# A change to a kernel

A Trainium2 kernel in raw Bass. Each change is traced through the code before it is run; then its result is given, and at the end why.

## The inputs

From the reference program:

~~~python
D_MODEL = 2048
BATCH = 1
SEQ = 512
DEPTH = 1
GRID_W = 64
CTX_LEN = 256
DIFF_HEADS = 8
DIFF_HALF = 64
DIFF_VDIM = 2 * DIFF_HALF
DIFF_W = DIFF_HEADS * DIFF_VDIM
MLSTM_HEADS = 8
MLSTM_DHEAD = 128
ML_W = MLSTM_HEADS * MLSTM_DHEAD
MLSTM_CONV = 5
MLSTM_CHUNK = 64
N_GATES = 4
MIX_W = DIFF_W + ML_W
IN_SPLITS = (DIFF_W, 2 * DIFF_W, 3 * DIFF_W, 3 * DIFF_W + 2 * ML_W,
             3 * DIFF_W + 3 * ML_W, 3 * DIFF_W + 4 * ML_W)
IN_COLS = 3 * DIFF_W + 4 * ML_W + N_GATES * MLSTM_HEADS
Q_BLOCK = 128
ROPE_BASE = 10000.0
PEER_HEADS = 8
PEER_NKEYS = 128
PEER_EXPERTS = PEER_NKEYS * PEER_NKEYS
PEER_DQ = 256
PEER_TOPK = 16
PEER_TOKEN_BLOCK = 128
DEEPNORM_ALPHA = (2.0 * DEPTH) ** 0.25
DEEPNORM_BETA = (8.0 * DEPTH) ** -0.25
LN_EPS = 1e-5
RMS_EPS = 1e-6
kernel_name = 'hybrid_diffattn_mlstm_peer_dit'
_drawn_inputs = setup_inputs
def setup_inputs(seed: int = 0) -> dict:
    key = jax.random.key(seed)
    ks = jax.random.split(key, 26)
    f32 = jnp.float32
    D, L, H = D_MODEL, DEPTH, MLSTM_HEADS
    def nrm(k, shape, s):
        return s * jax.random.normal(k, shape, f32)
    fgate_bias = jnp.linspace(3.0, 6.0, H, dtype=f32)
    gate_b = jnp.stack([nrm(ks[10], (L, H), 0.1),
                        fgate_bias + nrm(ks[11], (L, H), 0.1),
                        nrm(ks[12], (L, H), 0.1),
                        fgate_bias + nrm(ks[13], (L, H), 0.1)], axis=1)
    return {
        'x': nrm(ks[0], (BATCH, SEQ, D), 1.0),
        'c': nrm(ks[1], (BATCH, D), 1.0),
        'ctx': nrm(ks[2], (BATCH, CTX_LEN, D), 1.0),
        'c_ctx': nrm(ks[3], (D,), 1.0),
        'w_ada': nrm(ks[4], (L, D, 6 * D), 0.5 * D ** -0.5),
        'b_ada': nrm(ks[5], (L, 6 * D), 0.02),
        'w_in': nrm(ks[6], (L, D, IN_COLS), D ** -0.5),
        'conv_w': nrm(ks[7], (L, MLSTM_CONV, 2 * ML_W), MLSTM_CONV ** -0.5),
        'conv_b': nrm(ks[8], (L, 2 * ML_W), 0.02),
        'gate_b': gate_b,
        'diff_lambda': nrm(ks[9], (L, 4, DIFF_HALF), 0.1),
        'diff_norm_g': 1.0 + nrm(ks[14], (L, DIFF_VDIM), 0.02),
        'mlstm_norm_g': 1.0 + nrm(ks[15], (L, MLSTM_DHEAD), 0.02),
        'w_out': nrm(ks[16], (L, MIX_W, D), DEEPNORM_BETA * MIX_W ** -0.5),
        'ln1_g': 1.0 + nrm(ks[17], (L, D), 0.02),
        'ln1_b': nrm(ks[18], (L, D), 0.02),
        'ln2_g': 1.0 + nrm(ks[19], (L, D), 0.02),
        'ln2_b': nrm(ks[20], (L, D), 0.02),
        'peer_wq': nrm(ks[21], (L, D, PEER_HEADS * PEER_DQ), D ** -0.5),
        'peer_keys': nrm(ks[22], (L, 2, PEER_HEADS, PEER_NKEYS, PEER_DQ // 2), (PEER_DQ // 2) ** -0.5),
        'peer_u': nrm(ks[23], (L, PEER_EXPERTS, D), D ** -0.5),
        'peer_v': nrm(ks[24], (L, PEER_EXPERTS, D), DEEPNORM_BETA * (PEER_HEADS * PEER_TOPK) ** -0.5),
    }
def setup_inputs(seed=0):
    import zlib
    import numpy as np
    out = dict(_drawn_inputs(seed))
    spreads = {}
    factors = {'ctx': 3.04,
     'b_ada': 5.445,
     'conv_w': 3.541,
     'conv_b': 8.0,
     'diff_lambda': 8.0,
     'diff_norm_g': 8.0,
     'mlstm_norm_g': 8.0,
     'ln1_g': 2.82,
     'ln1_b': 2.84,
     'ln2_g': 2.919,
     'ln2_b': 2.871,
     'peer_wq': 7.441,
     'peer_keys': 7.458,
     'peer_u': 8.0,
     'peer_v': 7.443}
    for name, (base, spread) in spreads.items():
        noise = np.random.default_rng([zlib.crc32(name.encode()), seed]).standard_normal(out[name].shape)
        drawn = base * np.exp(spread * noise) if base else spread * noise
        out[name] = jnp.asarray(drawn.astype(out[name].dtype))
    for name, factor in factors.items():
        out[name] = (out[name] * factor).astype(out[name].dtype)
    return out
~~~

## The kernel

This version passes the check below. Parts that the changes do not touch are left out, as marked.

~~~python
import numpy as np
from contextlib import ExitStack
import concourse.bass as bass
from concourse import mybir
P = 128
D = 2048
KT = D // P
SEQ, CTX = 512, 256
T = SEQ + CTX
LT, CT = SEQ // P, CTX // P
H = 8
HD = 128
HALF = 64
NGATES = 4
CONV = 5
PAD = CONV // 2
GRID_W = 64
TOPK = 16
# ... lines 19 to 24 left out
CHUNK = 512
# ... lines 26 to 32 stand in the diff
WBUF = 4
QUARTERS = H * NPROJ * 4
NEG = -3.0e38
DT = 3
# ... lines 37 to 41 left out
GC = 16
# ... lines 43 to 49 stand in the diff
    with ExitStack() as top:
        def sb(name, shape, dt=f32, ctx=top):
            return ctx.enter_context(nc.sbuf_tensor(name, shape, dt))
        at = {}
        def sb_at(name, shape, dt=f32, ctx=top):
            at[name] = -(-nc.sbuf_base // 32) * 32
            return sb(name, shape, dt, ctx)
        def over(name, under, shape, dt=f32, skip=0):
            return nc.alloc_sbuf_tensor_at(name, shape, dt, offset=at[under] + skip)
# ... lines 59 to 73 stand in the diff
        colv = sb("colv", [P, 20, H], ctx=phase_a)
        m0b = sb("m0b", [P, 2, H], ctx=phase_a)
        Mrow = sb("Mrow", [H, 2, SEQ], ctx=phase_a)
        s_small = sem("small_loaded")
# ... lines 78 to 100 left out
        R = over("R", "hH", [P, SH_CHUNKS * CHUNK], skip=2 * KT * CHUNK * 4 + KT * P * 4)
        s_hh = sem("inputs_high")
        with b1:
# ... lines 104 to 114 left out
            with nc.Block() as block:
# ... lines 116 to 122 stand in the diff
                    sp.dma_start(lam4[:].rearrange("p a d -> p (a d)"), lamv.partition_broadcast(P)).then_inc(s_small, 16)
                    sp.dma_start(wg[:], wgate.rearrange("(k p) g -> p k g", p=P)).then_inc(s_small, 16)
                    wv = wada.rearrange("(k p) n -> p k n", p=P)
                    sp.dma_start(wr[:, 0, :, :], wv[:, :, 0:CHUNK]).then_inc(s_wa[0], 16)
                    sp.dma_start(wr[:, 1, :, :], wv[:, :, CHUNK:2 * CHUNK]).then_inc(s_wa[1], 16)
                    sp.dma_start(hT[:, :, 0:SEQ], xT.rearrange("(k p) t -> p k t", p=P)).then_inc(s_x, 16)
                    sp.dma_start(hT[:, :, SEQ:T], cxT.rearrange("(k p) t -> p k t", p=P)).then_inc(s_x, 16)
                    wv4 = wada.rearrange("(k p) (n c) -> p k n c", p=P, c=CHUNK)
                    with sp.Fori(1, SH_CHUNKS // 2) as n:
                        for j in range(2):
                            sp.wait_ge(s_ada_pe, 2 * n + j - 1)
                            sp.dma_start(wr[:, j, :, :], wv4[:, :, 2 * n + j, :]).then_inc(s_wa[j], 16)
# ... lines 135 to 138 left out
                def _(act):
# ... lines 140 to 210 left out
        s_tab = sem("tables_loaded")
        pe_qtr, act_evac, pool_w = sem("proj_quarters_summed"), sem("proj_kept"), sem("proj_weights_split")
        ml_stored, at_stored = sem("ml_out_stored"), sem("at_out_stored")
        dve_conv, act_silu = sem("conv_done"), sem("conv_silu_done")
# ... lines 215 to 222 left out
        act_exp, dve_w, pe_t = sem("scores_exp"), sem("weights"), sem("weights_turned")
# ... lines 224 to 238 stand in the diff
            rawc = sb("rawc", [P, CTX + 2 * PAD], ctx=phase_a)
# ... lines 240 to 243 left out
            vaug = sb("vaug", [P, LT + CT, HD + 2], ctx=phase_a)
            kw = sb("kw", [P, 2, CT, HD], ctx=phase_a)
            onesH = sb("onesH", [H, P], ctx=phase_a)
            C0 = sb("C0", [P, 2, HD + 1], ctx=phase_a)
# ... lines 248 to 254 stand in the diff
            gE = over("gE", "G", [H, 2, T], skip=24 * T)
            ones8 = over("ones8", "G", [H, T], skip=32 * T)
# ... lines 257 to 276 left out
            nm = sb("nm", [P, 2], ctx=phase_a)
# ... lines 278 to 283 stand in the diff
            TILE = {k: i for i, k in enumerate(MLK + DFK)}
# ... lines 285 to 290 stand in the diff
                    for g, dst in enumerate((gI[:, 0, :], gF[:, 0, :], gI[:, 1, :], gF[:, 1, :])):
                        sp.dma_start(dst, gts_dram[g * H:(g + 1) * H, :]).then_inc(s_gate_mv, 16)
                    sp.dma_start(rp[:].rearrange("p a t -> p (a t)"), rope).then_inc(s_tab, 16)
                    sp.dma_start(cw[:].rearrange("p a t -> p (a t)"), convw).then_inc(s_tab, 16)
                    sp.dma_start(cb[:], convb).then_inc(s_tab, 16)
                    for b in range(WBUF):
                        sp.dma_start(WR[:, b, :, :], wseq[b]).then_inc(w_loaded[b], 16)
                    def weights(r):
# ... lines 299 to 310 stand in the diff
                    def half(h, kind, j):
                        tile = TILE[kind]
# ... lines 313 to 317 left out
                        for q in (2 * j, 2 * j + 1):
                            pe.wait_ge(pool_w, 4 * NPROJ * h + 4 * tile + q + 1)
# ... lines 320 to 351 left out
                    def st(h, t):
# ... lines 353 to 357 left out
                    def nsum(h, t):
# ... lines 359 to 365 left out
                        bank = 5 if t % 2 == 0 else 3
# ... lines 367 to 373 stand in the diff
                        pe.wait_ge(dve_hn, h + 1)
# ... lines 375 to 396 left out
                    def turn(h, q):
                        pe.wait_ge(dve_w, 4 * h + q + 1)
                        if q == 0:
                            pe.wait_ge(act_v, h + 1)
                        else:
                            pe.wait_ge(dve_pn, 4 * h + q)
                        for t in range(LT + CT):
                            last = pe.transpose(PS[:, 6 + t // 4, (t % 4) * P:(t % 4 + 1) * P], Wt[:, t * P:(t + 1) * P], ident)
                        last.then_inc(pe_t, 1)
                    def pv(h, q):
                        pe.wait_ge(act_wt, 4 * h + q + 1)
                        for t in range(LT + CT):
                            last = pe.matmul(PS[:, 7, 256:384], WT[:, t, :], V[:, t, :], start=(t == 0), stop=(t == LT + CT - 1))
                        last.then_inc(pe_p, 1)
                    def outT(h):
                        pe.wait_ge(dve_an, h + 1)
# ... lines 413 to 418 stand in the diff
                        half(h, "dv", 0); nsum(h, 0); nsum(h, 1); half(h, "dv", 1); nsum(h, 2); nsum(h, 3)
                        m5(h)
                    def stage_b(h, proj):
                        g = h + 1
                        if proj: half(g, "mq", 0)
# ... lines 424 to 429 stand in the diff
                        pv(h, 0)
                        if proj: half(g, "mv", 0)
                        turn(h, 1); scores(h, 2)
                        if proj: half(g, "mv", 1)
                        pv(h, 1)
# ... lines 435 to 441 stand in the diff
                        half(0, kind, 1)
# ... lines 443 to 458 left out
                def _(act):
# ... lines 460 to 525 left out
                    def exps(h, q):
                        act.wait_ge(dve_max, 4 * h + q + 1)
                        for a in range(2):
                            act.activation(E[:, a, 0:SEQ], PS[:, 3 + a, :], ACT.Exp, scale=HALF ** -0.5, bias=nm[:, a:a + 1],
                                           accum_out=Z[:, 0, a:a + 1])
                            last = act.activation(E[:, a, SEQ:T], PS[:, 5, a * CTX:(a + 1) * CTX], ACT.Exp, scale=HALF ** -0.5,
                                                  bias=nm[:, a:a + 1], accum_out=Z[:, 1, a:a + 1])
# ... lines 533 to 539 left out
                    def stage_b(h, proj):
# ... lines 541 to 550 left out
                        if proj: keep_mv(g)
                        keep_wt(h, 2)
# ... lines 553 to 558 stand in the diff
                    act.activation(gE[:], gE[:], ACT.Exp, scale=-1.0)
                    act.drain()
                    act.activation(gE[:], gE[:], ACT.Ln, bias=1.0).then_inc(s_lf1, 1)
# ... lines 562 to 573 left out
                def _(pool):
# ... lines 575 to 609 left out
                def _(dve):
# ... lines 611 to 623 left out
                    def ctx_keys(h):
                        dve.tensor_scalar(Mh[:].rearrange("p d t -> p (d t)"), Mrow[:].rearrange("p d t -> p (d t)"),
                                          ident[0:H, bass.ds(h, 1)], None, ALU.mult)
                        dve.wait_ge(pe_m1, h + 1)
                        dve.tensor_copy(vaug[:, LT:LT + CT, 0:HD], PS[:, 7, 0:CTX].rearrange("p (t c) -> p t c", c=HD))
                        for d in range(2):
                            for t in range(CT):
                                last = dve.tensor_scalar(kw[:, d, t, :], PS[:, 7, (2 + t) * P:(3 + t) * P],
                                                         colv[:, 16 + d * CT + t, bass.ds(h, 1)], HD ** -0.5, ALU.mult, ALU.mult)
                        last.then_inc(dve_m1, 1)
                    def decayed_queries(h):
                        dve.wait_ge(act_g, h + 1)
                        for d in range(2):
                            last = dve.tensor_tensor(G[:, d, :], G[:, d, :], mq[:], ALU.mult)
                        last.then_inc(dve_qg, 1)
                    def decayed_scores(h, t):
                        dve.wait_ge(pool_d, 4 * h + t + 1)
# ... lines 641 to 647 stand in the diff
                        dve.scalar_tensor_tensor(sqd[:], src, 1.0, src, ALU.mult, ALU.mult, accum_out=o)
# ... lines 649 to 651 left out
                    def divide(h, t):
# ... lines 653 to 689 left out
                    def maxima(h, q):
                        dve.wait_ge(pe_s, 4 * h + q + 1)
                        dve.tensor_reduce(mx[:, 0:2], PS[:, 3:5, :], AX.X, ALU.max)
                        dve.tensor_reduce(mx[:, 2:4], PS[:, 5, :].rearrange("p (a c) -> p a c", a=2), AX.X, ALU.max)
                        dve.drain()
                        dve.tensor_tensor(nm[:], mx[:, 0:2], mx[:, 2:4], ALU.max)
                        dve.drain()
                        dve.tensor_scalar(nm[:], nm[:], -HALF ** -0.5, None, ALU.mult).then_inc(dve_max, 1)
                    def weights(h, q):
                        dve.wait_ge(act_exp, 4 * h + q + 1)
                        dve.tensor_tensor(rz[:], Z[:, 0, :], Z[:, 1, :], ALU.add)
                        dve.drain()
                        dve.reciprocal(rz[:], rz[:])
                        dve.drain()
                        dve.tensor_tensor(rz[:, 1:2], rz[:, 1:2], neglam[:], ALU.mult)
                        if q:
                            dve.wait_ge(pe_t, 4 * h + q)
                        dve.tensor_scalar(Wt[:], E[:, 0, :], rz[:, 0:1], None, ALU.mult)
                        dve.drain()
                        dve.scalar_tensor_tensor(Wt[:], E[:, 1, :], rz[:, 1:2], Wt[:], ALU.mult, ALU.add).then_inc(dve_w, 1)
                    def keep_att(h, q):
                        dve.wait_ge(pe_p, 4 * h + q + 1)
                        dve.tensor_copy(on[:, q, :], PS[:, 7, 256:384]).then_inc(dve_pn, 1)
                        dve.drain()
                        squares(ss[:, 1, q:q + 1], on[:, q, :])
                    def att_norm(h):
# ... lines 716 to 718 left out
                        dve.tensor_tensor(on[:], on[:], ss[:, 1, :].unsqueeze(2).to_broadcast([P, LT, HD]), ALU.mult).then_inc(dve_an, 1)
# ... lines 720 to 750 stand in the diff
                    dve.wait_ge(s_tab, 49)
# ... lines 752 to 791 left out
                    stage_b(H - 1, False)
        sb_at("ring_place", [P, 2, KT, CHUNK])
        assert at["ring_place"] == at["hH"]
        mixT = sb_at("mixT", [P, KT, SEQ])
        x1 = sb_at("x1", [P, LT, D])
        x1_dram = nc.dram_tensor("x1_dram", (SEQ, D), f32, kind="Internal").ap()
        vecs = sb_at("vecs", [P, 4, D])
# ... lines 799 to 816 stand in the diff
# ... lines 817 to 827 left out
        def row_stats(dve, tiles, sem_stat, sem_std, n):
            for t in tiles:
                dve.bn_aggr(mv2[:, t, :], st6[:, t, :, :].rearrange("p a b -> p (a b)"))
            ts = slice(tiles[0], tiles[-1] + 1)
            var = mv2[:, ts, 1:2].rearrange("p a b -> p (a b)")
            mean = mv2[:, ts, 0:1].rearrange("p a b -> p (a b)")
            dve.drain()
            dve.tensor_scalar(rsd[:, ts], var, LN_EPS, None, ALU.add).then_inc(sem_stat, 1)
            dve.wait_ge(sem_std, n)
            dve.reciprocal(rsd[:, ts], rsd[:, ts])
            dve.drain()
            return dve.scalar_tensor_tensor(nmr[:, ts], mean, -1.0, rsd[:, ts], ALU.mult, ALU.mult)
# ... lines 840 to 871 left out
        def dense_gelu(act, n):
            act.wait_ge(s_pa, GROUP * n + GROUP)
# ... lines 874 to 880 stand in the diff
            mixL = over("mixL", "mixT", [P, KT, SEQ], f32r)
# ... lines 882 to 888 stand in the diff
            pairT = over("pairT", "kys", [P, 3, DTOK], skip=4 * GROUP * DTOK)
            h2T = ring[:, 0, :, :]
# ... lines 891 to 917 left out
            keys2 = over("keys2", "kys", [P, 2, GC], skip=4 * GROUP * DTOK + 12 * DTOK)
            yg = carve(0, [P, LT, CHUNK], src=kys[:].rearrange("p a k -> p (a k)"))
# ... lines 920 to 948 stand in the diff
                        if t == 0:
                            sp.dma_start(kys[:].rearrange("p a k -> p (a k)"), keysT).then_inc(s_keys, 16)
                    for j in range(2):
                        sp.dma_start(wqb[:, j, :, :], wq[j]).then_inc(s_wq[j], 16)
                    with sp.Fori(1, PH) as n:
                        for j in range(2):
                            sp.wait_ge(s_qpe, 2 * n + j - 1)
                            sp.dma_start(wqb[:, j, :, :], wq[2 * n + j]).then_inc(s_wq[j], 16)
# ... lines 957 to 970 left out
                    for s in range(2):
# ... lines 972 to 990 stand in the diff
                                    tok, dst = slice(t * P, (t + 1) * P), PS[:, 4 * j + t, :]
                                    for i in range(OUK):
# ... lines 993 to 996 left out
                                last.then_inc(s_ope, 1)
# ... lines 998 to 1091 left out
                def _(act):
# ... lines 1093 to 1101 stand in the diff
                    with act.Fori(1, OUT_CHUNKS) as c:
                        for u in range(OUNITS):
                            out_high(c, u)
                    act.wait_ge(s_stat, 1)
                    act.activation(rsd[:], rsd[:], ACT.Sqrt).then_inc(s_std, 1)
                    def normalise(t):
                        act.activation(x1[:, t, :], x1[:, t, :], ACT.Identity, scale=rsd[:, t:t + 1], bias=nmr[:, t:t + 1]).then_inc(s_z, 1)
                    act.wait_ge(s_nmr, 1)
# ... lines 1110 to 1144 left out
                    with act.Fori(0, GROUNDS) as r:
                        for s in range(2):
                            act.wait_ge(s_gst[s], 16 * r + 1)
                            for c in range(2):
                                for b in range(2):
                                    act.wait_ge(s_gpe, 8 * r + 4 * s + 2 * c + b + 5)
                                    t0 = GC * c + 8 * b
                                    act.activation(GS[:, s, :, t0:t0 + 8], PS[:, 2 + 2 * b:4 + 2 * b, :].rearrange("p a (t i) -> p i (a t)", i=NKEYS),
                                                   ACT.Copy).then_inc(s_gev, 1)
                @block.vector
                def _(dve):
# ... lines 1156 to 1160 left out
                    for _ in range(2):
# ... lines 1162 to 1178 stand in the diff
                    dve.drain()
# ... lines 1180 to 1182 left out
                    with dve.Fori(0, OUT_CHUNKS // 2) as n:
                        for j in range(2):
                            c = 2 * n + j
                            dve.wait_ge(s_ope, OUNITS * c + OUNITS)
# ... lines 1187 to 1271 left out
        s_vh, s_vl = sem("v_high_parts"), sem("v_low_parts")
# ... lines 1273 to 1280 stand in the diff
            Vb = sb("Vb", [P, GROUP, D], ctx=b4)
# ... lines 1282 to 1294 left out
            with nc.Block() as block:
                @block.sync
                def _(sp):
# ... lines 1298 to 1301 left out
                    def turn(n, more):
                        if more:
                            for j in range(GROUP):
                                sp.wait_ge(s_pa, GROUP * n + j + GROUP + 1)
                                u_block(sp, n + 2, j)
                        sp.wait_ge(s_m, n + 1)
                        g_block(n + 1)
                        for c in range(OUT_CHUNKS):
                            sp.wait_ge(s_po, NOUT * n + DT * (c + 1))
                            v_chunk(sp, n + 1, c)
# ... lines 1312 to 1344 left out
                    def turn(n, i, more):
                        v_rows(n, i, 0); v_rows(n, i, 1)
                        if more:
                            stage_in(n + 1, 1 - i)
                            u_rows(n + 1, 1 - i, 0); u_rows(n + 1, 1 - i, 1)
# ... lines 1350 to 1380 left out
                def _(act):
# ... lines 1382 to 1384 left out
                    def turn(n, more, last=False):
                        for c in range(OUT_CHUNKS):
                            v_high(n, c)
                        if more:
                            u_high(act, n + 2, 0)
                        act.wait_ge(s_act, n + 1)
                        act.activation(dots[:], dots[:], ACT.Gelu).then_inc(s_dgelu, 1)
                        if not last:
                            act.wait_ge(s_m, n + 1)
                            dense_gelu(act, n + 1)
                        if more:
                            u_high(act, n + 2, 1)
                    with act.Fori(0, NG - 2) as n:
# ... lines 1398 to 1407 stand in the diff
                        dve.wait_ge(s_vh, OUT_CHUNKS * n + c + 1)
# ... lines 1409 to 1418 left out
                    def add(n, o):
                        part = x1[:, o % DT, chunk[o // DT]]
# ... lines 1421 to 1456 left out
                    with dve.Fori(0, NG - 2) as n:
                        turn(n, True)
# ... lines 1459 to 1465 stand in the diff
                    for t in range(LT):
# ... lines 1467 to 1470 left out
                        dve.drain()
# ... lines 1472 to 1478 stand in the diff
def constants():
    turn = np.zeros((P, P), np.float32)
# ... lines 1481 to 1486 left out
    iota = np.tile(np.arange(P, dtype=np.float32), (P, 1))
# ... lines 1488 to 1493 left out
    return np.concatenate([np.eye(P, dtype=np.float32), turn, iota], 1), rope
def kernel(x, c, ctx, c_ctx, w_ada, b_ada, w_in, conv_w, conv_b, gate_b, diff_lambda, diff_norm_g,
# ... lines 1496 to 1498 left out
    con = np.ascontiguousarray
    w_in = np.asarray(w_in)[0]
    b_ada = np.asarray(b_ada)[0]
    w = w_in[:, :NPROJ * H * HD].reshape(4, QK, P, NPROJ, H, HD)[:, :, :, [3, 4, 5, 6, 0, 1, 2]]
    consts, rope = constants()
# ... lines 1504 to 1510 stand in the diff
        "convb": con(np.asarray(conv_b)[0].reshape(2 * H, HD).T),
# ... lines 1512 to 1527 left out
~~~

## The check

Each version is built for the chip and then run in the instruction-level simulator with its race detector on. The run must end, and the outputs must be finite and agree with the reference within bounds. A version can fail by a data race, a semaphore race, a deadlock, NaN or inf, wrong values, a read of memory that it has not written, or a refusal by the build. The simulator fills memory that was never written with NaN and refuses most reads of bytes that still belong to an earlier tile.

## Change 1, to the kernel above

~~~diff
--- before.py
+++ after.py
@@ -26,7 +26,8 @@
 SH_CHUNKS = 2 * D // CHUNK
 OUK = 2
 OUNITS = KT // OUK
-REST_CHUNKS = 4 * D // CHUNK
+REST = 4 * D // CHUNK
+PIECES = 2 * KT
 OUT_CHUNKS = D // CHUNK
 NPROJ = 7
 QK = KT // 4
@@ -43,7 +44,7 @@
 GCHUNKS = DTOK // GT
 GROUNDS = GCHUNKS // 2
 assert (LT - DT) * NEXP == NG * GROUP
-def program(nc, xT, x, cxT, ccol, wada, bcol, brow, wseq, wgate, gbias, convw, convb, lamv, gcol,
+def program(nc, xT, x, cxT, ccol, wada, bcol, bcolr, wseq, wgate, gbias, convw, convb, lamv, gcol,
             wout, lnv, wq, keysT, peer_u, peer_v, peer_ut, consts, rope, out):
     f32, f32r, u32 = mybir.dt.float32, mybir.dt.float32r, mybir.dt.uint32
     ALU, ACT, AX = mybir.AluOpType, mybir.ActivationFunctionType, mybir.AxisListType
@@ -59,15 +60,15 @@
         def sem(name):
             return top.enter_context(nc.semaphore(name))
         PS = top.enter_context(nc.psum_tensor("PS", [P, 8, 512], f32))
-        cst = sb("cst", [P, 3 * P])
-        ident, rotm, iota = cst[:, 0:P], cst[:, P:2 * P], cst[:, 2 * P:3 * P]
-        iota16 = iota[:, 0:TOPK]
+        cst = sb("cst", [P, 2 * P])
+        ident, rotm = cst[:, 0:P], cst[:, P:2 * P]
         gates_dram = nc.dram_tensor("gates_dram", (GCHUNKS, P, NKEYS * GT), f32, kind="Internal").ap()
         s_passed = sem("gpsimd_waits_passed")
         silc = sb("silc", [P, 2, KT])
         neglam = sb("neglam", [P, 1])
         gains = sb("gains", [P, 2])
         mix_dram = nc.dram_tensor("mix_dram", (D, SEQ), f32, kind="Internal").ap()
+        vec_dram = nc.dram_tensor("vec_dram", (4, D), f32, kind="Internal").ap()
         phase_a = ExitStack()
         hH = sb_at("hH", [P, KT, T], f32r, ctx=phase_a)
         hL = sb("hL", [P, KT, T], f32r, ctx=phase_a)
@@ -116,7 +117,7 @@
                 @block.sync
                 def _(sp):
                     sp.dma_start(cc[:].rearrange("p a k -> p (a k)"), ccol).then_inc(s_small, 16)
-                    sp.dma_start(cst[:], consts).then_inc(s_small, 16)
+                    sp.dma_start(cst[:], consts[:, 0:2 * P]).then_inc(s_small, 16)
                     sp.dma_start(bc[:], bcol).then_inc(s_small, 16)
                     sp.dma_start(gb[:], gbias).then_inc(s_small, 16)
                     sp.dma_start(gains[:], gcol).then_inc(s_small, 16)
@@ -224,15 +225,25 @@
         act_wt, pe_p, dve_pn = sem("weights_kept"), sem("values_summed"), sem("attention_kept")
         dve_as, act_as, dve_an = sem("at_squares"), sem("at_rms"), sem("at_normed")
         pe_o, dve_dout = sem("at_out_turned"), sem("at_out_kept")
+        s_aw = [sem("ada_piece_loaded0"), sem("ada_piece_loaded1")]
+        s_aused, s_asum, s_akept = sem("ada_pieces_added"), sem("ada_columns_summed"), sem("ada_columns_kept")
+        s_acols, s_apT, s_arow = sem("ada_columns_ready"), sem("ada_columns_turned"), sem("ada_rows_kept_and_stored")
+        s_mix = [sem("mixer_output_loaded0"), sem("mixer_output_loaded1")]
+        s_o = [sem(f"out_unit_loaded{i}") for i in range(4)]
         ring = over("ring", "hH", [P, 2, KT, CHUNK])
-        s_wb = [sem("chunk_loaded0"), sem("chunk_loaded1")]
+        ov = wout.rearrange("(k p) (n c) -> p k n c", p=P, c=CHUNK)
+        oR = over("oR", "hH", [P, 4, OUK, CHUNK])
+        def out_unit(sp, c, u):
+            sp.dma_start(oR[:, u % 4, :, :], ov[:, u * OUK:(u + 1) * OUK, c, :]).then_inc(s_o[u % 4], 16)
+        def mix_rows(sp, i, k0, k1):
+            sp.dma_start(mixT[:, k0:k1, :], mix_dram.rearrange("(k p) t -> p k t", p=P)[:, k0:k1, :]).then_inc(s_mix[i], 16)
         with phase_a:
             WR = sb_at("WR", [P, WBUF, QK, P], ctx=phase_a)
             WL = over("WL", "WR", [P, WBUF, QK, P], f32r)
-            WH = sb("WH", [P, WBUF, QK, P], f32r, ctx=phase_a)
+            WH = sb_at("WH", [P, WBUF, QK, P], f32r, ctx=phase_a)
             mst = sb("mst", [P, 2, SEQ], ctx=phase_a)
             rp = sb("rp", [P, 2, SEQ], ctx=phase_a)
-            cw = sb("cw", [P, 2 * H, CONV], ctx=phase_a)
+            cw = sb_at("cw", [P, 2 * H, CONV], ctx=phase_a)
             cb = sb("cb", [P, 2 * H], ctx=phase_a)
             rawq = sb("rawq", [P, SEQ + 2 * PAD], ctx=phase_a)
             rawk = sb("rawk", [P, SEQ + 2 * PAD], ctx=phase_a)
@@ -248,7 +259,7 @@
             Mh = sb("Mh", [H, 2, SEQ], ctx=phase_a)
             G = sb_at("G", [P, 2, SEQ], ctx=phase_a)
             DM = sb("DM", [P, 2, 2, SEQ], ctx=phase_a)
-            SD = sb("SD", [P, 2, LT, SEQ], ctx=phase_a)
+            SD = sb("SD", [P, 2 * 10 * P], ctx=phase_a)
             gI = over("gI", "G", [H, 2, T])
             gF = over("gF", "G", [H, 2, T], skip=8 * T)
             gA = over("gA", "G", [H, 2, T], skip=16 * T)
@@ -278,6 +289,13 @@
             Z = sb("Z", [P, 2, 2], ctx=phase_a)
             rz = sb("rz", [P, 2], ctx=phase_a)
             on = sb("on", [P, LT, HD], ctx=phase_a)
+            AW = sb("AW", [P, 2, CHUNK], ctx=phase_a)
+            acc = sb("acc", [P, 2, CHUNK], ctx=phase_a)
+            colR = sb("colR", [P, 4 * REST], ctx=phase_a)
+            ones1 = sb("ones1", [P, 1], ctx=phase_a)
+            bcR = over("bcR", "cw", [P, 4 * REST])
+            rowR = over("rowR", "WH", [4 * REST, P])
+            mixT = over("mixT0", "hH", [P, KT, SEQ], skip=8 * KT * CHUNK)
             MLK, DFK = ("mq", "mk", "mv", "mo"), ("dq", "dk", "dv")
             HAS_CTX = {"mk", "mv", "dk", "dv"}
             BANK = {"mq": 0, "mk": 1, "mv": 0, "mo": 1, "dq": 0, "dk": 1, "dv": 0}
@@ -285,6 +303,9 @@
             CTXBANK = 2
             def spans(d, st):
                 return (st * P, SEQ) if d == 0 else (0, (st + 1) * P)
+            def sd(d, st, t0, t1):
+                base = 10 * P * d + P * (sum(LT - i for i in range(st)) - st if d == 0 else sum(i + 1 for i in range(st)))
+                return SD[:, base + t0:base + t1]
             with nc.Block() as block:
                 @block.sync
                 def _(sp):
@@ -299,12 +320,36 @@
                         for b in range(WBUF):
                             sp.wait_ge(pe_qtr, WBUF * r + b - WBUF + 1)
                             sp.dma_start(WR[:, b, :, :], wseq[WBUF * r + b]).then_inc(w_loaded[b], 16)
-                    with sp.Fori(1, QUARTERS // WBUF) as r:
+                    wv4 = wada.rearrange("(k p) (n c) -> p k n c", p=P, c=CHUNK)
+                    def ada_piece(h, i):
+                        sp.wait_ge(s_aused, PIECES * h + i + 1)
+                        sp.dma_start(AW[:, i % 2, :], wv4[:, i % KT, SH_CHUNKS + 2 * h + i // KT, :]).then_inc(s_aw[i % 2], 16)
+                    SPREAD = (0, 4, 7, 11, 17, 21, 26, 32)
+                    for r in range(1, 4):
                         weights(r)
-                    wv = wada.rearrange("(k p) (n c) -> p k n c", p=P, c=CHUNK)
+                    with sp.Fori(0, H - 1) as h:
+                        for r in range(NPROJ):
+                            weights(NPROJ * h + r + 4)
+                            for i in range(SPREAD[r], SPREAD[r + 1]):
+                                ada_piece(h, i)
+                    for r in range(3):
+                        weights(NPROJ * (H - 1) + r + 4)
+                        for i in range(SPREAD[r], SPREAD[r + 1]):
+                            ada_piece(H - 1, i)
+                    sp.wait_ge(dve_conv, 2 * H)
+                    sp.dma_start(bcR[:], bcolr).then_inc(s_tab, 16)
                     sp.wait_ge(pe_qtr, QUARTERS)
-                    for j in range(2):
-                        sp.dma_start(ring[:, j, :, :], wv[:, :, SH_CHUNKS + j, :]).then_inc(s_wb[j], 16)
+                    for i in range(SPREAD[3], PIECES):
+                        ada_piece(H - 1, i)
+                    sp.wait_ge(ml_stored, 16 * (H - 1) + 1)
+                    sp.wait_ge(at_stored, 16 * (H - 1) + 1)
+                    mix_rows(sp, 0, 0, H - 1)
+                    mix_rows(sp, 0, H, 2 * H - 1)
+                    for u in range(4):
+                        out_unit(sp, 0, u)
+                    sp.wait_ge(s_arow, 1)
+                    sp.dma_start(vec_dram.rearrange("a (q c) -> (a q) c", c=P), rowR[:]).then_inc(s_arow, 16)
+                    sp.wait_ge(s_arow, 1 + 16)
                 @block.tensor
                 def _(pe):
                     B = lambda i: PS[:, i, :]
@@ -367,7 +412,7 @@
                         for d in range(2):
                             o = PS[:, bank, 256 * d:256 * d + HD + 1]
                             for n, s in enumerate(range(0, t + 1) if d == 0 else range(t, LT)):
-                                pe.matmul(o, SD[:, d, s, t * P:(t + 1) * P], vaug[:, s, 0:HD + 1], start=(n == 0), stop=False)
+                                pe.matmul(o, sd(d, s, t * P, (t + 1) * P), vaug[:, s, 0:HD + 1], start=(n == 0), stop=False)
                             last = pe.matmul(o, G[:, d, t * P:(t + 1) * P], C0[:, d, :], start=False, stop=True)
                         last.then_inc(pe_n, 1)
                     def m5(h):
@@ -413,6 +458,12 @@
                         for t in range(LT):
                             last = pe.transpose(PS[:, 6, t * P:(t + 1) * P], on[:, t, :], ident)
                         last.then_inc(pe_o, 1)
+                    def ada_columns(h, a):
+                        pe.wait_ge(s_aused, PIECES * h + KT * a + KT + 2)
+                        pe.wait_ge(s_akept, 2 * h + a + 1)
+                        for q in range(CHUNK // P):
+                            last = pe.matmul(PS[:, 2, CTX + 4 * a + q:CTX + 4 * a + q + 1], acc[:, a, q * P:(q + 1) * P], ones1[:], start=True, stop=True)
+                        last.then_inc(s_asum, 1)
                     def stage_a(h):
                         half(h, "dq", 0); m1(h); half(h, "dq", 1); m2(h)
                         half(h, "dk", 0); st(h, 0); st(h, 1); half(h, "dk", 1); st(h, 2); st(h, 3)
@@ -424,6 +475,7 @@
                         rot(h)
                         if proj: half(g, "mq", 1)
                         scores(h, 0)
+                        ada_columns(h, 0)
                         if proj: half(g, "mk", 0)
                         turn(h, 0); scores(h, 1)
                         if proj: half(g, "mk", 1)
@@ -435,7 +487,11 @@
                         if proj: half(g, "mo", 0)
                         turn(h, 2); scores(h, 3)
                         if proj: half(g, "mo", 1)
-                        pv(h, 2); turn(h, 3); pv(h, 3); outT(h)
+                        pv(h, 2); turn(h, 3); ada_columns(h, 1); pv(h, 3)
+                        if not proj:
+                            pe.wait_ge(s_acols, 1)
+                            pe.transpose(PS[0:4 * REST, 0, 0:P], colR[:], ident).then_inc(s_apT, 1)
+                        outT(h)
                     pe.wait_ge(s_tab, 48 + 1)
                     for kind in MLK:
                         half(0, kind, 0)
@@ -553,6 +609,9 @@
                         exps(h, 3)
                         if proj: silu_k(g); keep_mo(g)
                         keep_wt(h, 3)
+                        if not proj:
+                            act.wait_ge(s_apT, 1)
+                            act.activation(rowR[:], PS[0:4 * REST, 0, 0:P], ACT.Copy).then_inc(s_arow, 1)
                         rms(1, dve_as, h + 1, act_as)
                         store(h, 1, at_stored)
                     act.wait_ge(s_abs, 1)
@@ -641,7 +700,7 @@
                         dve.wait_ge(pe_st, 4 * h + t + 1)
                         for d in range(2):
                             l0, l1 = spans(d, t)
-                            last = dve.scalar_tensor_tensor(SD[:, d, t, l0:l1], PS[:, 6 + t % 2, l0:l1], HD ** -0.5, DM[:, t % 2, d, l0:l1],
+                            last = dve.scalar_tensor_tensor(sd(d, t, l0, l1), PS[:, 6 + t % 2, l0:l1], HD ** -0.5, DM[:, t % 2, d, l0:l1],
                                                             ALU.mult, ALU.mult)
                         last.then_inc(dve_sd, 1)
                     def squares(o, src):
@@ -720,31 +779,56 @@
                         dve.wait_ge(pe_o, h + 1)
                         dve.wait_ge(at_stored, 16 * h + 1)
                         dve.tensor_scalar(mst[:, 1, :], PS[:, 6, :], gains[:, 0:1], None, ALU.mult).then_inc(dve_dout, 1)
+                    def ada(h, a, k0, k1):
+                        for k in range(k0, k1):
+                            i = KT * a + k
+                            dve.drain()
+                            if k == 0:
+                                dve.wait_ge(s_asum, 2 * h + a + 1)
+                            dve.wait_ge(s_aw[i % 2], 16 * (KT * h + i // 2) + 16)
+                            if k == 0:
+                                dve.tensor_scalar(acc[:, a, :], AW[:, i % 2, :], silc[:, 0, k:k + 1], None, ALU.mult).then_inc(s_aused, 1)
+                            else:
+                                dve.scalar_tensor_tensor(acc[:, a, :], AW[:, i % 2, :], silc[:, 0, k:k + 1], acc[:, a, :],
+                                                         ALU.mult, ALU.add).then_inc(s_aused, 1)
+                    def ada_keep(h, a):
+                        dve.wait_ge(s_asum, 2 * h + a + 3)
+                        dve.tensor_copy(colR[:, bass.ds(8 * h + 4 * a, 4)], PS[:, 2, CTX + 4 * a:CTX + 4 * a + 4]).then_inc(s_akept, 1)
                     def stage_a(h):
-                        ctx_keys(h); decayed_queries(h)
+                        ctx_keys(h); ada(h, 0, 0, 2); decayed_queries(h); ada(h, 0, 2, 4)
                         for t in range(LT):
-                            decayed_scores(h, t)
+                            decayed_scores(h, t); ada(h, 0, t + 4, t + 5)
                         for t in range(LT):
-                            divide(h, t)
+                            divide(h, t); ada(h, 0, 2 * t + 8, 2 * t + 10)
                         ml_norm(h)
                     def stage_b(h, proj):
                         g = h + 1
-                        rope_qk(h); maxima(h, 0)
+                        rope_qk(h); maxima(h, 0); ada(h, 1, 0, 2)
                         if proj: conv_q(g)
-                        weights(h, 0); maxima(h, 1); weights(h, 1); keep_att(h, 0)
+                        weights(h, 0); ada_keep(h, 0); maxima(h, 1); ada(h, 1, 2, 5); weights(h, 1); ada(h, 1, 5, 7); keep_att(h, 0)
                         if proj: conv_k(g)
-                        maxima(h, 2); weights(h, 2); keep_att(h, 1)
-                        maxima(h, 3); weights(h, 3); keep_att(h, 2); keep_att(h, 3)
+                        ada(h, 1, 7, 9); maxima(h, 2); ada(h, 1, 9, 12); weights(h, 2); ada(h, 1, 12, 13); keep_att(h, 1)
+                        maxima(h, 3); ada(h, 1, 13, KT); weights(h, 3); keep_att(h, 2)
+                        ada_keep(h, 1)
+                        if not proj:
+                            dve.wait_ge(s_tab, 48 + 1 + 16)
+                            dve.drain()
+                            dve.tensor_tensor(colR[:], colR[:], bcR[:], ALU.add).then_inc(s_acols, 1)
+                        keep_att(h, 3)
                         att_norm(h)
                     for pad in (rawq[:, 0:PAD], rawq[:, PAD + SEQ:], rawk[:, 0:PAD], rawk[:, PAD + SEQ:], rawc[:, 0:PAD], rawc[:, PAD + CTX:]):
                         dve.memset(pad, 0.0)
                     dve.memset(vaug[:, :, HD:HD + 2], 1.0)
                     dve.memset(onesH[:], 1.0)
+                    dve.memset(ones1[:], 1.0)
                     dve.memset(qz[HALF:P, 0, :], 0.0)
                     dve.memset(qz[0:HALF, 1, :], 0.0)
                     dve.drain().then_inc(s_tab, 1)
                     for s in (ml_stored, at_stored):
                         dve.drain().then_inc(s, 1)
+                    for s in (s_aused, s_asum, s_akept):
+                        for _ in range(2):
+                            dve.drain().then_inc(s, 1)
                     dve.memset(ones8[:], 1.0)
                     dve.wait_ge(s_gate_mv, 64)
                     dve.scalar_tensor_tensor(gE[:], gF[:], -1.0, gF[:], ALU.mult, ALU.max).then_inc(s_abs, 1)
@@ -799,18 +883,18 @@
         lng = sb_at("lng", [P, 2, D])
         eidx = sb("eidx", [P, NG, GROUP], u32)
         gate = sb("gate", [P, NG, GROUP])
+        iota = sb("iota", [P, P])[:, :]
+        iota16 = iota[:, 0:TOPK]
         st6 = sb("st6", [P, LT, 4, 6])
         mv2 = sb("mv2", [P, LT, 2])
         rsd = sb("rsd", [P, LT])
         nmr = sb("nmr", [P, LT])
         h2 = mixT[:].rearrange("p k t -> p (k t)").rearrange("p (t d) -> p t d", t=LT)
-        s_mix, s_mh = sem("mixer_output_loaded"), sem("mixer_output_high")
-        s_o = [sem(f"out_unit_loaded{i}") for i in range(4)]
+        s_mh = sem("mixer_output_high")
         s_oh, s_ol, s_ope = sem("out_unit_high"), sem("out_unit_low"), sem("out_units_multiplied")
         s_nmr, s_z, s_zused, s_x1 = sem("ln_stats_final"), sem("rows_normalised"), sem("normalised_rows_used"), sem("residual_ready")
         s_ld3, s_x3 = sem("vectors_loaded"), sem("residual_and_ln1_loaded")
-        s_rep = sem("silu_spread3")
-        s_cpe, s_cev = sem("chunk_summed"), sem("chunk_kept")
+        s_cev = sem("chunk_kept")
         s_keys = sem("keys_loaded")
         s_wq = [sem("query_weights_loaded0"), sem("query_weights_loaded1")]
         s_stat, s_std = sem("ln_stats"), sem("ln_std")
@@ -874,7 +958,6 @@
             act.activation(gl[:], PS[:, 0:GROUP, 0:DTOK], ACT.Gelu).then_inc(s_ge, 1)
         b3 = ExitStack()
         with b3:
-            oR = over("oR", "ring_place", [P, 4, OUK, CHUNK])
             oL = over("oL", "ring_place", [P, 4, OUK, CHUNK], f32r)
             oH = over("oH", "ring_place", [P, 4, OUK, CHUNK], f32r, skip=4 * OUK * CHUNK * 4)
             mixH = over("mixH", "ring_place", [P, KT, SEQ], f32r, skip=KT * CHUNK * 4)
@@ -882,7 +965,6 @@
             wqb = sb_at("wqb", [P, 2, KT, P], ctx=b3)
             kys = sb_at("kys", [P, 2 * PH, NKEYS], ctx=b3)
             gl = over("gl", "kys", [P, GROUP, DTOK])
-            silB = wqb[:, 0, :, :]
             O2 = over("O2", "lng", [P, 2, GC, P])
             W1 = over("W1", "wqb", [P, 2, GC, P])
             GS = over("GS", "x1", [P, 2, NKEYS, GT])
@@ -920,29 +1002,24 @@
             with nc.Block() as block:
                 @block.sync
                 def _(sp):
-                    wv = wada.rearrange("(k p) (n c) -> p k n c", p=P, c=CHUNK)
-                    ov = wout.rearrange("(k p) (n c) -> p k n c", p=P, c=CHUNK)
-                    for i in range(4):
-                        sp.dma_start(vecs[:, i, :], brow[i:i + 1, :].partition_broadcast(P)).then_inc(s_ld3, 16)
-                    sp.dma_start(mixT[:], mix_dram.rearrange("(k p) t -> p k t", p=P)).then_inc(s_mix, 16)
-                    with sp.Fori(1, REST_CHUNKS // 2) as n:
-                        for j in range(2):
-                            sp.wait_ge(s_cpe, 2 * n + j - 1)
-                            sp.dma_start(ring[:, j, :, :], wv[:, :, SH_CHUNKS + 2 * n + j, :]).then_inc(s_wb[j], 16)
+                    mix_rows(sp, 1, H - 1, H)
+                    mix_rows(sp, 1, 2 * H - 1, 2 * H)
+                    def vector(i):
+                        sp.dma_start(vecs[:, i, :], vec_dram[i:i + 1, :].partition_broadcast(P)).then_inc(s_ld3, 16)
+                    vector(0)
                     sp.dma_start(x1[:], x.rearrange("(t p) d -> p t d", p=P)).then_inc(s_x3, 16)
+                    for u in range(4, OUNITS):
+                        sp.wait_ge(s_ope, u - 3)
+                        out_unit(sp, 0, u)
+                    for i in range(1, 4):
+                        vector(i)
                     for i in range(2):
                         sp.dma_start(lng[:, i, :], lnv[i:i + 1, :].partition_broadcast(P)).then_inc(s_x3, 16)
-                    def out_unit(c, u):
-                        sp.dma_start(oR[:, u % 4, :, :], ov[:, u * OUK:(u + 1) * OUK, c, :]).then_inc(s_o[u % 4], 16)
-                    sp.wait_ge(s_cpe, REST_CHUNKS - 1)
-                    for u in range(OUNITS):
-                        if u >= 4:
-                            sp.wait_ge(s_ope, u - 3)
-                        out_unit(0, u)
+                    sp.dma_start(iota, consts[:, 2 * P:3 * P]).then_inc(s_x3, 16)
                     with sp.Fori(1, OUT_CHUNKS) as c:
                         for u in range(OUNITS):
                             sp.wait_ge(s_ope, OUNITS * c + u - 3)
-                            out_unit(c, u)
+                            out_unit(sp, c, u)
                     for t in range(LT):
                         sp.wait_ge(s_x1, t + 1)
                         sp.dma_start(x1_dram[t * P:(t + 1) * P, :], x1[:, t, :]).then_inc(s_spill, 16)
@@ -972,19 +1049,10 @@
                         sp.wait_ge(s_gst[s], 16 * GROUNDS + 1)
                 @block.tensor
                 def _(pe):
-                    pe.wait_ge(s_rep, 1)
-                    with pe.Fori(0, REST_CHUNKS // 2) as n:
-                        for j in range(2):
-                            pe.wait_ge(s_wb[j], 16 * n + 16)
-                            pe.wait_ge(s_cev, 2 * n + j + 1)
-                            for k in range(KT):
-                                last = pe.matmul(PS[:, j, :], silB[:, k, :], ring[:, j, k, :], start=(k == 0), stop=(k == KT - 1))
-                            last.then_inc(s_cpe, 1)
-                    pe.wait_ge(s_cev, REST_CHUNKS + 2)
                     with pe.Fori(0, OUT_CHUNKS // 2) as n:
                         for j in range(2):
                             c = 2 * n + j
-                            pe.wait_ge(s_cev, c + REST_CHUNKS + 1)
+                            pe.wait_ge(s_cev, c + 1)
                             for u in range(OUNITS):
                                 pe.wait_ge(s_ol, OUNITS * c + u + 1)
                                 for t in range(LT):
@@ -1093,9 +1161,11 @@
                     def out_high(c, u):
                         act.wait_ge(s_o[u % 4], 16 * (2 * c + u // 4) + 16)
                         act.activation(oH[:, u % 4, :, :], oR[:, u % 4, :, :], ACT.Copy).then_inc(s_oh, 1)
-                    act.wait_ge(s_mix, 16)
-                    act.wait_ge(s_cpe, REST_CHUNKS)
                     for u in range(OUNITS):
+                        if u == 0:
+                            act.wait_ge(s_mix[0], 32)
+                        elif u == H // OUK - 1:
+                            act.wait_ge(s_mix[1], 32)
                         ks = slice(u * OUK, (u + 1) * OUK)
                         act.activation(mixH[:, ks, :], mixT[:, ks, :], ACT.Copy).then_inc(s_mh, 1)
                         out_high(0, u)
@@ -1162,17 +1232,9 @@
                         dve.drain().then_inc(s_gev, 1)
                     for _ in range(4):
                         dve.drain().then_inc(s_gpe, 1)
-                    dve.tensor_copy(silB, silc[:, 0, :].unsqueeze(2).to_broadcast([P, KT, P])).then_inc(s_rep, 1)
-                    dve.wait_ge(s_ld3, 4 * 16)
-                    vflat = vecs[:].rearrange("p a d -> p (a d)")
-                    with dve.Fori(0, REST_CHUNKS // 2) as n:
-                        for j in range(2):
-                            dve.wait_ge(s_cpe, 2 * n + j + 1)
-                            part = vflat[:, bass.ds((2 * n + j) * CHUNK, CHUNK)]
-                            dve.tensor_tensor(part, PS[:, j, :], part, ALU.add).then_inc(s_cev, 1)
-                    dve.drain()
+                    dve.wait_ge(s_ld3, 64)
+                    dve.wait_ge(s_x3, 16 * 4)
                     dve.tensor_scalar(vecs[:, 2, :], vecs[:, 2, :], 1.0, None, ALU.add)
-                    dve.wait_ge(s_x3, 16 * 3)
                     tmp = kys[:].rearrange("p a k -> p (a k)")
                     dve.drain()
                     dve.tensor_tensor(tmp, lng[:, 1, :], vecs[:, 2, :], ALU.mult)
@@ -1273,8 +1335,7 @@
         s_po, s_m, s_add = sem("dense_outputs"), sem("dense_gated"), sem("dense_added")
         s_gdone = sem("sums_done")
         s_ln4, s_back = sem("ln2_loaded"), [sem(f"residual_back{t}") for t in range(LT)]
-        s_nmr4, s_z4, s_gained = sem("ln2_stats_final"), sem("ln2_rows_normalised"), sem("ln2_rows_gained")
-        s_stat4, s_std4 = sem("ln2_stats"), sem("ln2_std")
+        s_gained = sem("ln2_rows_gained")
         s_y, s_out = sem("rows_finished"), sem("rows_stored")
         with b4:
             Ub = lng
@@ -1398,10 +1459,10 @@
                         turn(n, True)
                     turn(NG - 2, False); turn(NG - 1, False, True)
                     for t in range(LT):
-                        act.wait_ge(s_stat4, t + 1)
-                        act.activation(rsd[:, t:t + 1], rsd[:, t:t + 1], ACT.Sqrt).then_inc(s_std4, 1)
-                        act.wait_ge(s_nmr4, t + 1)
-                        act.activation(h2[:, t, :], h2[:, t, :], ACT.Identity, scale=rsd[:, t:t + 1], bias=nmr[:, t:t + 1]).then_inc(s_z4, 1)
+                        act.wait_ge(s_stat, t + 2)
+                        act.activation(rsd[:, t:t + 1], rsd[:, t:t + 1], ACT.Sqrt).then_inc(s_std, 1)
+                        act.wait_ge(s_nmr, t + 2)
+                        act.activation(h2[:, t, :], h2[:, t, :], ACT.Identity, scale=rsd[:, t:t + 1], bias=nmr[:, t:t + 1]).then_inc(s_z, 1)
                 @block.vector
                 def _(dve):
                     def v_low(n, c):
@@ -1459,7 +1520,7 @@
                     turn(NG - 2, False); turn(NG - 1, False)
                     dve.drain().then_inc(s_gdone, 1)
                     def gained(t):
-                        dve.wait_ge(s_z4, t + 1)
+                        dve.wait_ge(s_z, LT + t + 1)
                         if t == 0:
                             dve.wait_ge(s_ln4, 32)
                         dve.tensor_tensor(h2[:, t, :], h2[:, t, :], lng[:, 0, :], ALU.mult).then_inc(s_gained, 1)
@@ -1472,7 +1533,7 @@
                         for i in range(4):
                             dve.bn_stats(st6[:, t, i, :], h2[:, t, i * 512:(i + 1) * 512])
                         dve.drain()
-                        row_stats(dve, [t], s_stat4, s_std4, t + 1).then_inc(s_nmr4, 1)
+                        row_stats(dve, [t], s_stat, s_std, t + 2).then_inc(s_nmr, 1)
                         if t:
                             gained(t - 1)
                     gained(LT - 1)
@@ -1504,7 +1565,7 @@
     arrays = {
         "xT": con(np.asarray(x)[0].T), "x": con(np.asarray(x)[0]), "cxT": con(np.asarray(ctx)[0].T),
         "ccol": con(np.concatenate([np.asarray(c)[0].reshape(KT, P).T, np.asarray(c_ctx).reshape(KT, P).T], 1)),
-        "wada": con(np.asarray(w_ada)[0]), "bcol": con(b_ada[:2 * D].reshape(2 * KT, P).T), "brow": con(b_ada[2 * D:].reshape(4, D)),
+        "wada": con(np.asarray(w_ada)[0]), "bcol": con(b_ada[:2 * D].reshape(2 * KT, P).T), "bcolr": con(b_ada[2 * D:].reshape(4 * KT, P).T),
         "wseq": con(w.transpose(4, 3, 0, 2, 1, 5).reshape(QUARTERS, P, QK, P)),
         "wgate": con(w_in[:, 7 * H * HD:]), "gbias": con(np.asarray(gate_b)[0].reshape(NGATES * H, 1)),
         "convw": con(np.asarray(conv_w)[0].reshape(CONV, 2 * H, HD).transpose(2, 1, 0).reshape(P, 2 * H * CONV)),
~~~

### Trace

1. Diff in order.
 - Constants: `REST` = 16, `PIECES` = 32.
 - `cst` loses `iota`; `vec_dram` is added.
 - Semaphores `s_aw`, `s_aused`, `s_asum`, `s_akept`, `s_acols`, `s_apT`, `s_arow`; `s_mix` becomes a pair; `oR` lies over `hH` and the early `mixT` over `hL`.
 - `SD` is packed to 2560 floats; `AW`, `acc`, `colR`, `ones1`, `bcR` (over `cw`), `rowR` (over `WH`).
 - SP interleaves ada pieces with weight rounds. PE gets `ada_columns` in bank 2, columns 256 to 263, and a transpose in bank 0. ACT keeps `rowR`. DVE gets `ada` and `ada_keep`.
 - b3 loses the ada matmuls, and `s_cev` waits drop by `REST_CHUNKS`; `iota` is loaded there. b4 reuses `s_stat`, `s_std`, `s_nmr`, `s_z`.

2. Packed `SD`. For d=0 the bases are 0, 384, 640, 768, so spans land at 0..512, 512..896, 896..1152, 1152..1280. For d=1, from 1280: 0..128, 128..384, 384..768, 768..1280. Disjoint, 2560 in all. `nsum` reads s<=t for d=0 and s>=t for d=1, always inside the stored span.

3. Weight rounds. Before, r ran 1..55. Now 1..3, then 7h+4..7h+10 for h=0..6 (4..52), then 53..55. Every round is issued once.

4. Piece slots. `s_aused` is primed to 2; piece i waits 32h+i+1, which is the count after piece i-2. The first two pass on the priming; h=0, i=2 needs 3, piece 0's increment. `s_aw[i % 2]` is awaited at 16*(16h+i//2)+16, the right trip, and each slot has one DMA in flight. DVE consumes 2+2+4+8 = 16 for a=0 and 2+3+2+2+3+1+3 = 16 for a=1. `acc[a]` is rewritten after `s_asum` >= 2h+a+1, the count after head h-1's columns.

5. Does SP deadlock, since one queue carries weights and pieces? Round 7h+4 loads "dq". Piece 2 then needs piece 0 consumed, after `ctx_keys`, which needs m1, after half(dq,0): loaded. Piece 6 needs piece 4, after `decayed_scores(h,0)`, which needs "dk", round 7h+5, issued earlier. Piece 10 needs piece 8, after `divide(h,0)`, needing "dv", round 7h+6. Piece 20 needs piece 18, after `maxima(h,1)`, behind half(mk,0), round 7h+8. Piece 31 needs piece 29, after `maxima(h,3)`, behind half(mo,0), round 7h+10. Each round precedes the pieces that need it, so no cycle appears. On the last head `bcR` precedes the pieces, and `s_acols` comes before `keep_att(h,3)`, whose `pv` precedes the transpose.

6. Row assembly. Column 8h+4a+q is 128-block 4*(2h+a)+q, matching `bcolr` and the `(a q) c` view of `vec_dram`. `bcR` takes 256 bytes of `cw`'s 320, after `dve_conv` 16; the increments per head are in left-out lines. `rowR` is written after all projections. SP waits `s_arow` 17, so the store has landed.

7. Early `mixT`. `hH` and `hL` are 49152 bytes each; skip 65536 plus 32768 ends at 98304, the end of `hL`. It is loaded after `pe_qtr` QUARTERS. `ring_place` is 65536 bytes, so the later `mixT` has the same address. Head 6's rows are stored at 16*7+1 = 113. ACT waits `s_mix[1]` at u=3, which covers row 7, and row 15 follows.

8. b3 and b4 counts. With two primed increments, `s_cev` >= c+1 is chunk c-2's keep; the priming's target is in a left-out line, but the old total REST_CHUNKS+2 agrees. `s_x3` has four DMAs, awaited at 64. `s_stat` and `s_nmr` stand at 1 after b3, so t+2 fits; `s_z` stands at 4, so LT+t+1 fits.

9. Gate overlays on `G`. `ones8` lies at skip 24576, 3072 bytes, to 27648; `gE` ends at 24576. `G`+`DM`+`SD` was 4096+8192+16384 = 28672 and covered it. Now it is 4096+8192+10240 = 22528. So the end of `gE` and all of `ones8` lie on the tensors after `SD`, declared in lines left out. If `qz` is among the first, `dve.memset(ones8[:], 1.0)` overwrites its fresh zeros on 8 partitions; if an early-kept tile is there, it races. What lies there is not printed, so this stays open.

10. Bank 2. `ada_columns(h,0)` uses `start=True`; does that clear bits under an open context group? It follows half(g,"mq",1) and precedes half(g,"mk",0); the second call follows half(g,"mo",1). Neither "mq" nor "mo" has a context, so no group is open.

11. Does `ada_keep` meet a PE write in bank 2? For a=1 the next context tile is half(h+1,"dk",0), behind `outT`, which waits `dve_an`, after `ada_keep(h,1)`: ordered. For a=0, PE issues `ada_columns(h,0)` and then at once half(g,"mk",0), "mk" being in `HAS_CTX` with `CTXBANK = 2`. DVE reads bank 2 in `ada_keep(h,0)` only after `weights(h,0)`. The PE's wait on `s_akept` for this keep is in `ada_columns(h+1,0)`, and turn(h,0), which waits `dve_w`, stands after half(mk,0). half itself is unchanged by the diff and cannot name `s_akept`.

12. At h=0: scores(0,0), then columns (`s_asum` 3), then half(1,"mk",0) as soon as `pool_w` allows. On the other side maxima, exps, `conv_q(1)` and `weights(0,0)` run before DVE reads columns 256..259. Both touch bank 2 on all partitions with no order. The columns are disjoint, but the Trainium skill's PSUM page says a TensorE write and a VectorE read in one bank and quadrant collide even at disjoint columns. The exact context matmul lines are left out; the bank comes from the printed `CTXBANK`.

13. Weighing: the counts and the queue order hold. The bank 2 overlap repeats on heads 0 to 6 and is unordered in printed lines; the shrunken overlay base adds a second hazard of race or wrong values, dependent on hidden layout. Whether disjoint columns are reported as a bank conflict is the main doubt. The forecast is a data race, met first at `ada_keep(0,0)` against half(1,"mk",0).

Verdict before the run: it fails with a data race (chance of passing: 40 in 100).

### Result

The version failed with a data race.

~~~text
PsumBankConflict: PSUM bank conflict (core 0): DVE READ(PS) and the earlier PE WRITE(PS) both use PSUM bank 2, partitions 0-31, and nothing orders them: the earlier instruction is PE instruction #903 and engine DVE is only synchronized with PE instructions through #855.
Prior Instruction I-1906 :  PE Matmult out=[dt.float32@PS_set+1024:[[4096, 128], [1, 256]]] in=[dt.float32r@hH_set+5888:[[12288, 128], [1, 256]], dt.float32r@WL_346_set+896:[[2048, 128], [1, 128]]] start_tensor_calc=False stop_tensor_calc=False tile_size=(128, 128) tile_position=(0, 0)  update:S[proj_quarters_summed]++1
Current Instruction I-3731 : DVE TensorCopy out=[dt.float32@colR_set:R[DVE_tmp_3736][[64, 128], [1, 4]]] in=[dt.float32@PS_set+1280:[[4096, 128], [1, 4]]]  update:S[ada_columns_kept]++1
~~~

## Why change 1 failed

Another version passed the same check. Against the failing version (the hunks that bear on the fault; 5 others are left out):

~~~diff
--- before.py
+++ after.py
@@ -448,8 +448,14 @@
                         for t in range(LT + CT):
                             last = pe.transpose(PS[:, 6 + t // 4, (t % 4) * P:(t % 4 + 1) * P], Wt[:, t * P:(t + 1) * P], ident)
                         last.then_inc(pe_t, 1)
+                    def ada_columns(h, a):
+                        pe.wait_ge(s_aused, PIECES * h + KT * a + KT + 2)
+                        for q in range(CHUNK // P):
+                            pe.matmul(PS[:, 7, 384 + q:385 + q], acc[:, a, q * P:(q + 1) * P], ones1[:], start=True, stop=True)
                     def pv(h, q):
                         pe.wait_ge(act_wt, 4 * h + q + 1)
+                        if q in (0, LT - 1):
+                            ada_columns(h, q // (LT - 1))
                         for t in range(LT + CT):
                             last = pe.matmul(PS[:, 7, 256:384], WT[:, t, :], V[:, t, :], start=(t == 0), stop=(t == LT + CT - 1))
                         last.then_inc(pe_p, 1)
@@ -458,12 +464,6 @@
                         for t in range(LT):
                             last = pe.transpose(PS[:, 6, t * P:(t + 1) * P], on[:, t, :], ident)
                         last.then_inc(pe_o, 1)
-                    def ada_columns(h, a):
-                        pe.wait_ge(s_aused, PIECES * h + KT * a + KT + 2)
-                        pe.wait_ge(s_akept, 2 * h + a + 1)
-                        for q in range(CHUNK // P):
-                            last = pe.matmul(PS[:, 2, CTX + 4 * a + q:CTX + 4 * a + q + 1], acc[:, a, q * P:(q + 1) * P], ones1[:], start=True, stop=True)
-                        last.then_inc(s_asum, 1)
                     def stage_a(h):
                         half(h, "dq", 0); m1(h); half(h, "dq", 1); m2(h)
                         half(h, "dk", 0); st(h, 0); st(h, 1); half(h, "dk", 1); st(h, 2); st(h, 3)
@@ -475,7 +475,6 @@
                         rot(h)
                         if proj: half(g, "mq", 1)
                         scores(h, 0)
-                        ada_columns(h, 0)
                         if proj: half(g, "mk", 0)
                         turn(h, 0); scores(h, 1)
                         if proj: half(g, "mk", 1)
@@ -768,6 +767,8 @@
                         dve.scalar_tensor_tensor(Wt[:], E[:, 1, :], rz[:, 1:2], Wt[:], ALU.mult, ALU.add).then_inc(dve_w, 1)
                     def keep_att(h, q):
                         dve.wait_ge(pe_p, 4 * h + q + 1)
+                        if q in (0, LT - 1):
+                            dve.tensor_copy(colR[:, bass.ds(8 * h + 4 * (q // (LT - 1)), 4)], PS[:, 7, 384:388])
                         dve.tensor_copy(on[:, q, :], PS[:, 7, 256:384]).then_inc(dve_pn, 1)
                         dve.drain()
                         squares(ss[:, 1, q:q + 1], on[:, q, :])
@@ -783,17 +784,12 @@
                         for k in range(k0, k1):
                             i = KT * a + k
                             dve.drain()
-                            if k == 0:
-                                dve.wait_ge(s_asum, 2 * h + a + 1)
                             dve.wait_ge(s_aw[i % 2], 16 * (KT * h + i // 2) + 16)
                             if k == 0:
                                 dve.tensor_scalar(acc[:, a, :], AW[:, i % 2, :], silc[:, 0, k:k + 1], None, ALU.mult).then_inc(s_aused, 1)
                             else:
                                 dve.scalar_tensor_tensor(acc[:, a, :], AW[:, i % 2, :], silc[:, 0, k:k + 1], acc[:, a, :],
                                                          ALU.mult, ALU.add).then_inc(s_aused, 1)
-                    def ada_keep(h, a):
-                        dve.wait_ge(s_asum, 2 * h + a + 3)
-                        dve.tensor_copy(colR[:, bass.ds(8 * h + 4 * a, 4)], PS[:, 2, CTX + 4 * a:CTX + 4 * a + 4]).then_inc(s_akept, 1)
                     def stage_a(h):
                         ctx_keys(h); ada(h, 0, 0, 2); decayed_queries(h); ada(h, 0, 2, 4)
                         for t in range(LT):
@@ -805,16 +801,14 @@
                         g = h + 1
                         rope_qk(h); maxima(h, 0); ada(h, 1, 0, 2)
                         if proj: conv_q(g)
-                        weights(h, 0); ada_keep(h, 0); maxima(h, 1); ada(h, 1, 2, 5); weights(h, 1); ada(h, 1, 5, 7); keep_att(h, 0)
+                        weights(h, 0); maxima(h, 1); ada(h, 1, 2, 5); weights(h, 1); ada(h, 1, 5, 7); keep_att(h, 0)
                         if proj: conv_k(g)
                         ada(h, 1, 7, 9); maxima(h, 2); ada(h, 1, 9, 12); weights(h, 2); ada(h, 1, 12, 13); keep_att(h, 1)
-                        maxima(h, 3); ada(h, 1, 13, KT); weights(h, 3); keep_att(h, 2)
-                        ada_keep(h, 1)
+                        maxima(h, 3); ada(h, 1, 13, KT); weights(h, 3); keep_att(h, 2); keep_att(h, 3)
                         if not proj:
                             dve.wait_ge(s_tab, 48 + 1 + 16)
                             dve.drain()
                             dve.tensor_tensor(colR[:], colR[:], bcR[:], ALU.add).then_inc(s_acols, 1)
-                        keep_att(h, 3)
                         att_norm(h)
                     for pad in (rawq[:, 0:PAD], rawq[:, PAD + SEQ:], rawk[:, 0:PAD], rawk[:, PAD + SEQ:], rawc[:, 0:PAD], rawc[:, PAD + CTX:]):
                         dve.memset(pad, 0.0)
~~~

`ada_columns(h, 0)` writes bank 2 columns 256 to 259, and PE goes straight on to `if proj: half(g, "mk", 0)`, whose context part also uses bank 2 (`CTXBANK = 2`). DVE runs `ada_keep(h, 0)` only after `weights(h, 0)`. Its wait on `s_asum` orders it after the columns only. PE's wait for that keep, `s_akept`, stands in the next head's `ada_columns`, too late.

The message fits: the read at PS+1280 is 2*512+256, bank 2, a=0. The write at PS+1024 covers columns 0 to 255. WL offset 896 is slot 1, k 3, and hH offset 5888 is 7*768+512, so this is a context matmul of a tile's quarter 1. That the tile is "mk" is likely.

The repair puts the columns in bank 7, 384 to 387, inside `pv` after `act_wt`. `keep_att` copies them after `pe_p` and before the increment of `dve_pn`, which the next `turn` awaits (`outT` awaits `dve_an` at the end of the head). That is a cure.

The bank rule comes from the message and the PSUM page, where a TensorE write against a VectorE read collides even at disjoint columns, with an error and wrong reads. So a chip would be harmed if they overlap (not run).

The trace in hindsight. Steps 11 and 12 decided it, naming the very pair and the missing wait. No step that bears on the fault is false. Step 5 is loose on one point: on the last head `bcR` precedes pieces 11 to 31 only, since SP issues pieces 0 to 10 before it; the verdict does not rest on this. The main doubt of step 13, whether disjoint columns count as a conflict, is settled: they do. Step 9's arithmetic holds (28672 to 22528 bytes, `ones8` from 24576 to 27648), but its hazard was a guess about left-out tensors; no printed hunk of the passing version touches `SD` or the overlays on `G`, and that version passed, but 5 of its hunks are not printed. Step 8's totals for `s_cev`, `s_stat`, `s_nmr` and `s_z`, and the body of `half` in steps 11 and 12, rested on left-out lines. Step 7 matched the address of the two `mixT` handles, but did not ask whether a read through the second is refused because the bytes belong to the first; no printed hunk shows what the passing version does there. Whether the failing version would have been refused there is not run.

To carry over. When small results are parked in unused columns of a PSUM bank that another stream uses, find the next access, read or write, by another engine to that bank and quadrant, and the wait that holds it until the parked columns are read; disjoint columns do not excuse its absence.
